# A change to a kernel

A Trainium2 kernel in raw Bass. Each change is traced through the code before it is run; then its result is given, and at the end why.

## The inputs

From the reference program:

~~~python
D_MODEL = 1024
BATCH = 1
SEQ = 512
DEPTH = 1
N_Q_HEADS = 8
N_KV_HEADS = 2
HEAD_DIM = 64
ATTN_WIDTH = N_Q_HEADS * HEAD_DIM
WINDOW = 128
BLOCK = 128
CONV_WIDTH = D_MODEL - ATTN_WIDTH
CONV_K = 3
QKV_COLS = (N_Q_HEADS + 2 * N_KV_HEADS) * HEAD_DIM
IN_COLS = QKV_COLS + 3 * CONV_WIDTH
N_EXPERTS = 32
TOP_K = 4
D_FF = D_MODEL
SWIGLU_ALPHA = 1.702
SWIGLU_LIMIT = 7.0
MOE_BLOCK = 128
EPS = 1e-5
kernel_name = "hymba_conv_swa_sink_alibi_moe"
_drawn_inputs = setup_inputs
def setup_inputs(seed: int = 0) -> dict:
    key = jax.random.key(seed)
    ks = jax.random.split(key, 16)
    f32 = jnp.float32
    nrm = lambda k, shape, scale: jax.random.normal(k, shape, f32) * scale
    return {
        'x': nrm(ks[0], (BATCH, SEQ, D_MODEL), 1.0),
        'g_mix': 1.0 + nrm(ks[1], (DEPTH, D_MODEL), 0.02),
        'w_in': nrm(ks[2], (DEPTH, D_MODEL, IN_COLS), D_MODEL ** -0.5),
        'conv_w': nrm(ks[3], (DEPTH, CONV_K, CONV_WIDTH), CONV_K ** -0.5),
        'sinks': nrm(ks[4], (DEPTH, N_Q_HEADS), 0.5),
        'g_attn_out': 1.0 + nrm(ks[5], (DEPTH, ATTN_WIDTH), 0.02),
        'g_conv_out': 1.0 + nrm(ks[6], (DEPTH, CONV_WIDTH), 0.02),
        'w_out': nrm(ks[7], (DEPTH, D_MODEL, D_MODEL), D_MODEL ** -0.5),
        'g_ffn': 1.0 + nrm(ks[8], (DEPTH, D_MODEL), 0.02),
        'w_router': nrm(ks[9], (DEPTH, D_MODEL, N_EXPERTS), D_MODEL ** -0.5),
        'b_router': nrm(ks[10], (DEPTH, N_EXPERTS), 0.01),
        'w1': nrm(ks[11], (DEPTH, N_EXPERTS, D_MODEL, 2 * D_FF), D_MODEL ** -0.5),
        'b1': nrm(ks[12], (DEPTH, N_EXPERTS, 2 * D_FF), 0.02),
        'w2': nrm(ks[13], (DEPTH, N_EXPERTS, D_FF, D_MODEL), D_FF ** -0.5),
        'b2': nrm(ks[14], (DEPTH, N_EXPERTS, D_MODEL), 0.02),
        'g_final': 1.0 + nrm(ks[15], (D_MODEL,), 0.02),
    }
def setup_inputs(seed=0):
    import zlib
    import numpy as np
    out = dict(_drawn_inputs(seed))
    spreads = {}
    factors = {'b1': 6.77, 'b2': 7.859, 'g_final': 2.865}
    for name, (base, spread) in spreads.items():
        noise = np.random.default_rng([zlib.crc32(name.encode()), seed]).standard_normal(out[name].shape)
        drawn = base * np.exp(spread * noise) if base else spread * noise
        out[name] = __import__('jax').numpy.asarray(drawn.astype(out[name].dtype))
    for name, factor in factors.items():
        out[name] = (out[name] * factor).astype(out[name].dtype)
    return out
~~~

## The kernel

This version passes the check below. Parts that the changes do not touch are left out, as marked.

~~~python
from contextlib import ExitStack
import concourse.bass as bass
from concourse import mybir
F32 = mybir.dt.float32
F32R = mybir.dt.float32r
BF16 = mybir.dt.bfloat16
I32 = mybir.dt.int32
U32 = mybir.dt.uint32
ALU = mybir.AluOpType
ACT = mybir.ActivationFunctionType
AX_X = mybir.AxisListType.X
P = 128
D = 1024
SEQ = 512
TB = SEQ // P
KT = D // P
HEADS, KV_HEADS, HD = 8, 2, 64
GRP = HEADS // KV_HEADS
AW = HEADS * HD
CW = D - AW
CT = CW // P
CONV_K = 3
QKV = (HEADS + 2 * KV_HEADS) * HD
CONV_COLS = 3 * CW
QKV_TILES = QKV // P
# ... lines 26 to 69 left out
def layer_kernel(nc, x, g_mix, w_in, conv_w, sinks, g_attn_out, g_conv_out, w_out,
                 g_ffn, w_router, b_router, w1, b1, w2, b2, g_final, out):
    ctx = ExitStack()
    with ctx:
# ... lines 74 to 77 left out
        def sem(name):
            return ctx.enter_context(nc.semaphore(name))
# ... lines 80 to 84 left out
        xnT_lo = sb_r("xnT_lo", [P, TB, KT, P], nc.sbuf_base - TB * D * 4)
# ... lines 86 to 96 left out
        xnT_hi = sb_r("xnT_hi", [P, KT, SEQ], nc.sbuf_base - KT * SEQ * 4)
# ... lines 98 to 121 left out
        ones_bf = sb("ones_bf", [P, P], BF16)
# ... lines 123 to 175 left out
        ps = ctx.enter_context(nc.psum_tensor("ps", [P, 8, 512], F32))
        w_conv_sb = ring1[:, 0:KT * CONV_COLS].rearrange("p (k c) -> p k c", k=KT)
        w_lo_qkv = ring2_r[:, 0:KT * QKV].rearrange("p (k c) -> p k c", k=KT)
        w_lo_conv = ring1_r[:, 0:KT * CONV_COLS].rearrange("p (k c) -> p k c", k=KT)
        def weight_tile(m):
            if m < QKV_TILES:
                c0 = (AW, 0, P, 2 * P, 3 * P, AW + P)[m]
                raw, low, at = w_qkv_sb, w_lo_qkv, KT * QKV + (m % 2) * KT * P
            else:
                n, part = (m - QKV_TILES) // 3, (m - QKV_TILES) % 3
                c0 = (1, 2, 0)[part] * CW + n * P
                raw, low, at = w_conv_sb, w_lo_conv, ((n % 2) * 3 + part) * KT * P
            return raw[:, :, c0:c0 + P], low[:, :, c0:c0 + P], ring2_r[:, at:at + KT * P].rearrange("p (k c) -> p k c", k=KT)
# ... lines 189 to 191 left out
        w_qkv_sb = ring2[:, 0:KT * QKV].rearrange("p (k c) -> p k c", k=KT)
# ... lines 193 to 200 left out
        kT = mixer[:, 8 * SEQ:10 * SEQ].rearrange("p (g t) -> p g t", g=KV_HEADS)
        v_sb = mixer[:, 10 * SEQ:11 * SEQ].rearrange("p (t d) -> p t d", t=TB)
        c_gate = mixer[:, 11 * SEQ:12 * SEQ]
        attnT = qT
        mixT_hi = xnT_hi
        attnT_lo = mixer_r[:, 0, :].rearrange("p (c t) -> p c t", c=CT)
        convT_lo = mixer_r[:, 1, :].rearrange("p (c t) -> p c t", c=CT)
        attn_sq, attn_sqs, conv_y = (early[:, n * SEQ:(n + 1) * SEQ] for n in range(3))
        u_pad = early[:, 3 * SEQ:]
        upper = scores[:, HEADS // 2:, :].rearrange("p h s -> p (h s)")
        h2_tiles = h2_dram.rearrange("(t p) n -> t p n", p=P)
        bias_parts = ((bias_raw, 0), (upper[0:3 * E, :], 2 * FF))
        onehot = upper[:, 0:TB * TOPK * E].rearrange("p (t k e) -> p t k e", t=TB, k=TOPK)
        picked = upper[:, TB * TOPK * E:].rearrange("p (t k e) -> p t k e", t=TB, k=TOPK)
        gathered = scores[:, 0:HEADS // 2, :].rearrange("p h s -> p (h s)")
        gated_y = normed
        def ring(r, n=1):
            if r < PER:
                return ring_a[:, r:r + n, :]
# ... lines 220 to 225 stand in the diff
        def width(view, big):
            return view[:, 0:HALF * KT + (QUARTER * KT if big else 0)]
        B_GLU, B_BOTH, B_LIN, B_Y, B_T = 0, 1, 2, 4, 6
# ... lines 229 to 235 stand in the diff
        dve_step, act_step, pool_step = sem("dve_step"), sem("act_step"), sem("pool_step")
        consts_ready, alibi_ready, biases_ready = sem("consts_ready"), sem("alibi_ready"), sem("biases_ready")
        std_ready, xn_ready, xn_turned = sem("std_ready"), sem("xn_ready"), sem("xn_turned")
        xn_hi, xn_lo = sem("xn_hi"), sem("xn_lo")
        tile_hi, tile_lo = sem("tile_hi"), sem("tile_lo")
        k_ready, k_doubled = sem("k_ready"), sem("k_doubled")
        proj_done, proj_act, proj_dve = sem("proj_done"), sem("proj_act"), sem("proj_dve")
        scores_done, scores_read = sem("scores_done"), sem("scores_read")
        negmax_ready, exp_done = sem("negmax_ready"), sem("exp_done")
        part_done, c_ready, u_ready, conv_read = sem("part_done"), sem("c_ready"), sem("u_ready"), sem("conv_read")
        convy_ready, sq_ready, convT_ready = sem("convy_ready"), sem("sq_ready"), sem("convT_ready")
        probs_turned, pT_act, pT_dve = sem("probs_turned"), sem("pT_act"), sem("pT_dve")
        vT_ready, vT_turned, probs_ready = sem("vT_ready"), sem("vT_turned"), sem("probs_ready")
        pv_done, osq_ready, o_ready, osqs_ready, csqs_ready = sem("pv_done"), sem("osq_ready"), sem("o_ready"), sem("osqs_ready"), sem("csqs_ready")
        sums_done, gstd_ready = sem("sums_done"), sem("gstd_ready")
        wout_hi, wout_lo, mix_hi, mix_lo = sem("wout_hi"), sem("wout_lo"), sem("mix_hi"), sem("mix_lo")
        oproj_done, x2_half, std2_ready, h2_ready = sem("oproj_done"), sem("x2_half"), sem("std2_ready"), sem("h2_ready")
        h2_turned, h2_stored, tokens_ready = sem("h2_turned"), sem("h2_stored"), sem("tokens_ready")
        h2T_a, h2T_b = sem("h2T_a"), sem("h2T_b")
        logits_done, wrt_ready, negtop_ready, gexp_ready = sem("logits_done"), sem("wrt_ready"), sem("negtop_ready"), sem("gexp_ready")
        chosen_ready, rank_done, entries_ready = sem("chosen_ready"), sem("rank_done"), sem("entries_ready")
        pick_ready, tok_summed, sort_ready, order_done, order_ready = sem("pick_ready"), sem("tok_summed"), sem("sort_ready"), sem("order_done"), sem("order_ready")
# ... lines 258 to 300 left out
                run(i, i % 2)
        def overflow_count(eng):
            eng.wait_ge(ovf_in, 32)
            return eng.value_load(ovf_row[0:1, 2:3], min_val=0, max_val=MAX_OVERFLOW)
        def overflow_blocks(eng, n_ovf, run, finish=None):
            with eng.If(n_ovf > 0):
                with eng.Fori(0, MAX_OVERFLOW) as o:
                    with eng.If(n_ovf > o):
                        run(o, o + E)
                if finish:
                    finish()
        @block.sync
        def _(sp):
# ... lines 314 to 324 stand in the diff
                    sp.dma_start(upper[g * E:(g + 1) * E, :], b2[0]).then_inc(bias2_in, 16)
                for k in range(KT):
                    sp.dma_start(w_conv_sb[:, k, :], w_in_v[:, k, QKV:]).then_inc(conv_in, 16)
                for odd in range(2):
                    sp.dma_start(sink_b[:, odd * HEADS // 2:(odd + 1) * HEADS // 2],
                                 sinks[0].rearrange("(a b) -> b a", b=2)[odd].partition_broadcast(P)).then_inc(small_in, 16)
                sp.dma_start(g_attn[:, :], g_attn_out[0].rearrange("(c p) -> p c", p=P)).then_inc(small_in, 16)
                sp.dma_start(conv_wc[:, :, :], conv_w[0].rearrange("w (c p) -> p w c", p=P)).then_inc(small_in, 16)
                sp.dma_start(g_conv[:, :], g_conv_out[0].rearrange("(c p) -> p c", p=P)).then_inc(small_in, 16)
                sp.dma_start(gain_ffn[:, :], g_ffn[0].partition_broadcast(P)).then_inc(small_in, 16)
                sp.dma_start(w_rt[:, :, :], w_router[0].rearrange("(k p) e -> p k e", p=P)).then_inc(small_in, 16)
                sp.dma_start(b_rt[:, :], b_router[0].partition_broadcast(P)).then_inc(small_in, 16)
                sp.dma_start(gain_col[:, :], g_ffn[0].rearrange("(k p) -> p k", p=P)).then_inc(small_in, 16)
            sp.wait_ge(xn_ready, TB)
            sp.dma_start(gain_a[:, :], g_final.partition_broadcast(P)).then_inc(gfinal_in, 16)
            sp.wait_ge(k_ready, 2)
            sp.dma_start(kT[HD:P, 0, :], kT[0:HD, 0, :]).then_inc(k_doubled, 16)
            sp.dma_start(kT[0:HD, 1, :], kT[HD:P, 1, :]).then_inc(k_doubled, 16)
# ... lines 343 to 345 left out
            sp.wait_ge(part_done, 3 * (CT - 1))
            for c in W_OUT_EARLY:
                load_w_out(c, wout_early)
            for part, c in enumerate(W_OUT_LATE):
                sp.wait_ge(part_done, 3 * (CT - 1) + part + 1)
                load_w_out(c, wout_last if part else wout_late)
# ... lines 352 to 378 left out
            sp.wait_ge(part_done, 3 * CT)
# ... lines 380 to 422 left out
                    load_row(k)
            overflow_blocks(sp, n_ovf, load_overflow, finish_overflow)
            sp.wait_ge(all_scattered, 1)
            load_row(TOPK - 1)
            for t in range(TB):
                sp.wait_ge(fin_ready, t + 1)
                sp.dma_start(out[0, t * P:(t + 1) * P, :], y_rows(0, t)).then_inc(out_written, 16)
            sp.wait_ge(out_written, 16 * TB)
        @block.tensor
        def _(pe):
            mm = pe.matmul
            def turn_rows(src, bank):
                for k in range(KT):
# ... lines 436 to 467 stand in the diff
                    pe.wait_ge(proj_dve, 3)
                    pe.wait_ge(proj_act, 2)
                    pe.wait_ge(k_doubled, 32)
                if n and not g:
                    pe.wait_ge(u_ready, n)
                if n and g:
                    pe.wait_ge(conv_read, n)
                for j in range(2):
                    for odd in range(2):
                        h, half = GRP * g + 2 * j + odd, odd * HD
                        ins = mm(ps[:, 2 * g + odd, j * 2 * P + k0 * P:(j + 1) * 2 * P],
                                 qT[half:half + HD, h // 2, n * P:(n + 1) * P],
                                 kT[half:half + HD, g, (n - 1 + k0) * P:(n + 1) * P], start=True, stop=True)
# ... lines 481 to 491 left out
            def attend(n):
# ... lines 493 to 498 left out
                    pe.wait_ge(o_ready, n - 1)
                for g in range(KV_HEADS):
                    for kb in range(k0, 2):
                        for odd in range(2):
                            at = odd * (HEADS // 2) + 2 * g
                            ins = mm(ps[odd * HD:(odd + 1) * HD, 6 + n % 2, 2 * g * P:2 * (g + 1) * P],
                                     v_sb[:, n - 1 + kb, g * HD:(g + 1) * HD], probsT[:, at:at + 2, kb, :],
                                     start=(kb == k0), stop=(kb == 1))
                            if g == KV_HEADS - 1 and kb == 1:
                                ins.then_inc(pv_done, 1)
            scores_of(0, 0)
            scores_of(0, 1)
            pe.wait_ge(vT_ready, 1)
            for t in range(TB):
# ... lines 513 to 522 stand in the diff
                pe.wait_ge(probs_ready, n + 1)
                turn_probs(n, 0)
                turn_probs(n, 1)
                if n < TB - 1:
                    scores_of(n + 1, 0)
                turn_probs(n, 2)
                turn_probs(n, 3)
                if n < TB - 1:
                    scores_of(n + 1, 1)
            def out_parts(t, n, k):
                half, c = k // CT, k % CT
                rows, chunk = slice(t * P, (t + 1) * P), n * CT + k // 2
                return (ps[:, 2 * (t % 2) + half, :], mixT_hi[:, k, rows], (attnT_lo, convT_lo)[half][:, c, rows],
                        w_out_hi[:, W_OUT_PLACES[chunk], k % 2, :], w_out_lo[:, chunk, k % 2, :])
            def high_high(t):
                pe.wait_ge(mix_hi, t + 1)
                for k in range(KT):
                    if t == 0 and k % 2 == 0:
                        pe.wait_ge(wout_hi, k // 2 + 1)
                    bank, high, _, w_high, _ = out_parts(t, 0, k)
                    mm(bank, high, w_high, start=(k % CT == 0), stop=False)
            def low_high(t):
                pe.wait_ge(mix_lo, t + 1)
                for k in range(KT):
                    bank, _, low, w_high, _ = out_parts(t, 0, k)
                    mm(bank, low, w_high, start=False, stop=False)
            def high_low(t):
                for k in range(KT):
                    if t == 0 and k % 2 == 0:
                        pe.wait_ge(wout_lo, k // 2 + 1)
                    bank, high, _, _, w_low = out_parts(t, 0, k)
                    ins = mm(bank, high, w_low, start=False, stop=(k % CT == CT - 1))
# ... lines 555 to 565 left out
            def out_proj(t, n, amid=None):
# ... lines 567 to 571 left out
                for k in range(KT):
                    if amid and k == CT:
                        amid()
                    bank, high, low, w_high, w_low = out_parts(t, n, k)
                    mm(bank, high, w_high, start=(k % CT == 0), stop=False)
                    mm(bank, high, w_low, start=False, stop=False)
                    ins = mm(bank, low, w_high, start=False, stop=(k % CT == CT - 1))
                ins.then_inc(oproj_done, 1)
            def group_sums():
                pe.wait_ge(osqs_ready, TB)
                pe.wait_ge(csqs_ready, 1)
                for half, src in enumerate((attn_sqs, conv_sq[:, 0, :])):
                    for t in range(TB):
                        ins = mm(ps[:, 4, half * TB + t:half * TB + t + 1], src[:, t * P:(t + 1) * P], ones_col[:, :],
# ... lines 586 to 595 left out
            def keep_busy(count):
                for _ in range(count):
                    mm(ps[:, 3, :], bias_sel[:, 0, :], bias_split[:, 0:512], start=True, stop=True)
            def router(t):
# ... lines 600 to 608 left out
                for k in range(KT):
                    ins = mm(logits, xnT[:, k, t * P:(t + 1) * P], w_rt[:, k, :],
                             start=(k == 0), stop=(k == KT - 1))
                ins.then_inc(logits_done, 1)
            def rank(t):
# ... lines 614 to 619 left out
                ins = mm(own, earlier[:, :], chosen[:, t, :], start=True, stop=(t == 0))
                if t:
                    ins = mm(own, ones_bf[:, :], chosen_cum[:, t, :], start=False, stop=True)
# ... lines 623 to 626 left out
            def w1_bias(big, parity):
                for b, at in ((B_GLU, 0), (B_LIN, FF)):
                    for half in range(2):
                        mm(ps[half * HALF:(half + 1) * HALF, b, :], bias_sel[:, parity, half * HALF:(half + 1) * HALF],
                           bias_split[:, at + half * 512:at + (half + 1) * 512], start=True, stop=False)
                for q in range(4 if big else 0):
                    mm(ps[q * QUARTER:(q + 1) * QUARTER, B_BOTH, :], bias_sel[:, parity, q * QUARTER:(q + 1) * QUARTER],
# ... lines 634 to 659 left out
            for e in range(2):
                for t in range(TB):
                    for part in range(2):
                        ins = mm(ps[:, 5, e:e + 1], pick[:, e, t, :], tok_value[:, t, part:part + 1],
                                 start=(t == 0 and part == 0), stop=(t == TB - 1 and part == 1))
            ins.then_inc(tok_summed, 1)
            mm(ps[0:E, 4, 0:1], chosen_cum[:, TB, :], ones_bf[:, 0:1], start=True, stop=True)
            mm(ps[0:E, 4, E:2 * E], ones_bf[:, 0:E], chosen_cum[:, TB, :], start=True, stop=True).then_inc(counts_done, 1)
# ... lines 668 to 672 left out
            mm(ps[0:1, 5, 2 * E:3 * E], expert_no[:, :], in_place[:, :], start=True, stop=True)
            mm(ps[0:3 * E, 5, 3 * E:4 * E], ident_bf[:, :, :].rearrange("e s f -> e (s f)"), in_place[:, :], start=True, stop=True)
            mm(ps[:, 5, 4 * E:6 * E], ones_bf[0:E, :], diag[:, :, :].rearrange("e s f -> e (s f)"), start=True, stop=True).then_inc(order_done, 1)
            keep_busy(5)
            pe.wait_ge(nb_ready, 1)
            mm(ps[0:OVF_ROWS, 4, 6 * E:7 * E], ovf_nb16[:, :], upto[:, :], start=True, stop=True)
            mm(ps[0:OVF_ROWS, 4, 7 * E:8 * E], ovf_nb16[:, :], ident_bf[:, 0, :], start=True, stop=True).then_inc(prefix_done, 1)
# ... lines 680 to 709 left out
            def w1_product(big, parity, slot, x_of, amid=None):
                for k0 in range(0, KT, GROUP):
                    if k0 and amid:
                        amid()
                    for k in range(k0, k0 + GROUP):
                        r, done, value = slot(k)
                        pe.wait_ge(done, value)
                        for b, at in ((B_GLU, 0), (B_LIN, FF)):
                            for half in range(2):
                                ins = mm(ps[half * HALF:(half + 1) * HALF, b, :], x_of(k)[0], ring(r)[:, 0, at + half * 512:at + (half + 1) * 512],
# ... lines 720 to 722 left out
                    for k in range(k0, k0 + GROUP if big else k0):
                        w = ring(slot(k)[0])[:, 0, :]
                        for q in range(4):
                            mm(ps[q * QUARTER:(q + 1) * QUARTER, B_BOTH, :], x_of(k)[1], quarter_cols(w, q),
                               start=False, stop=(k == KT - 1), tile_position=(0, q * QUARTER)).then_inc(slot_used, 1 + q // 2)
            def w2_product(big, parity, slot, bank):
                for half in range(2):
                    mm(ps[half * HALF:(half + 1) * HALF, bank, :], bias_sel[:, parity, half * HALF:(half + 1) * HALF],
                       bias_split[:, 2 * FF + half * 512:2 * FF + (half + 1) * 512], start=True, stop=False).then_inc(w2_begun, 1 if big else 3)
                for q in range(4 if big else 0):
                    mm(ps[q * QUARTER:(q + 1) * QUARTER, bank + 1, 0:256], bias_sel[:, parity, q * QUARTER:(q + 1) * QUARTER],
# ... lines 734 to 736 left out
                for at in range(0, len(steps), GROUP):
                    for s, j in steps[at:at + GROUP]:
# ... lines 739 to 741 left out
                        for half in range(2):
                            ins = mm(ps[half * HALF:(half + 1) * HALF, bank, :], actT[:, s % 2 * W2_K + j, s // 2 * HALF:(s // 2 + 1) * HALF],
# ... lines 744 to 746 left out
                    for s, j in steps[at:at + GROUP if big else at]:
                        for q in range(4):
                            ins = mm(ps[q * QUARTER:(q + 1) * QUARTER, bank + 1, 0:256], actT[:, 4 + j, s * QUARTER:(s + 1) * QUARTER],
# ... lines 750 to 753 left out
            def third_sums():
                pe.wait_ge(pick_ready, 3 * TB)
                for t in range(TB):
                    for part in range(2):
                        ins = mm(ps[:, 3, 0:1], pick[:, 0, t, :], tok_value[:, t, part:part + 1],
# ... lines 759 to 770 left out
            def second_product(i, parity, bank):
                pe.wait_ge(actT_ready, 2 * (i + 1))
                w2_product(BIG[i], parity, lambda k: (w2_slot(i, k) % RING, *arrived[w2_slot(i, k)]), bank)
# ... lines 774 to 801 left out
                pe.wait_ge(actT_ready, i * 2 + 2)
                w2_product(True, 0, lambda k: slot(KT + k), B_Y)
            overflow_blocks(pe, overflow_count(pe), overflow)
        @block.vector
        def _(dve):
            v = nc.vector
            chain = [0]
            def then(ins):
                chain[0] += 1
                ins.then_inc(dve_step, 1)
                dve.wait_ge(dve_step, chain[0])
            def norm(src, dst, gain, std_col, r_col, done):
                then(v.reciprocal(stat[:, r_col:r_col + 1], stat[:, std_col:std_col + 1]))
                return v.scalar_tensor_tensor(out=dst, in0=src, scalar=stat[:, r_col:r_col + 1], in1=gain,
                                              op0=ALU.mult, op1=ALU.mult).then_inc(done, 1)
            def low_tile(m):
                dve.wait_ge(tile_hi, m + 1)
                raw, low, high = weight_tile(m)
                v.tensor_tensor(low, raw, high.bitcast(F32), ALU.subtract).then_inc(tile_lo, 1)
            def low_xn(t):
                for b in range(2):
                    dve.wait_ge(xn_hi, 2 * t + b + 1)
                    half = slice(4 * b, 4 * b + 4)
                    v.tensor_tensor(xnT_lo[:, t, half, :], ps[:, 2 * t + b, :].rearrange("p (k t) -> p k t", k=4),
                                    xnT_hi[:, half, t * P:(t + 1) * P].bitcast(F32), ALU.subtract).then_inc(xn_lo, 1)
            v.memset(u_pad[:, 0:CONV_K - 1], 0.0)
            then(v.memset(chosen_cum[:, 0, :], 0.0))
            dve.wait_ge(gains_in, 16)
            for t in range(TB):
                dve.wait_ge(std_ready, t + 1)
# ... lines 832 to 840 stand in the diff
                dve.wait_ge(bias_hi, part + 1)
                v.tensor_tensor(bias_split[E:2 * E, cols], raw[E:2 * E, :], bias_split[E:2 * E, cols], ALU.subtract)
                v.tensor_tensor(raw[2 * E:3 * E, :], raw[2 * E:3 * E, :], bias_split[2 * E:3 * E, cols], ALU.subtract).then_inc(bias_res, 1)
            def bias_low(part):
                raw, at = bias_parts[part]
                cols = slice(at, at + raw.shape[1])
# ... lines 847 to 856 stand in the diff
            bias_rest(0)
            low_tile(3)
            bias_low(0)
            dve.wait_ge(proj_done, 3)
            v.tensor_copy(qT[:, 1, :], ps[:, 6, :]).then_inc(proj_dve, 1)
            low_tile(4)
            bias_rest(1)
            low_tile(5)
            bias_low(1)
            dve.wait_ge(proj_done, 5)
            v.tensor_copy(qT[:, 3, :], ps[:, 4, :]).then_inc(proj_dve, 1)
            def attended(n):
                dve.wait_ge(osq_ready, n + 1)
                v.tensor_tensor(attnT[:, :, n * P:(n + 1) * P], ps[:, 6 + n % 2, :].rearrange("p (c t) -> p c t", c=CT),
                                g_attn[:, :].unsqueeze(2).to_broadcast([P, CT, P]), ALU.mult).then_inc(o_ready, 1)
                v.tensor_reduce(attn_sqs[:, n * P:(n + 1) * P], attn_sq[:, :].rearrange("p (c t) -> p t c", c=CT), AX_X, ALU.add).then_inc(osqs_ready, 1)
            def biased_scores(n, g):
# ... lines 874 to 877 left out
                if n:
                    by_group = [at.rearrange("p (o g j) s -> p g o (j s)", o=2, g=KV_HEADS)[:, g, :, :] for at in (scores, alibi)]
                    then(v.scalar_tensor_tensor(out=by_group[0], in0=ps[:, 2 * g:2 * g + 2, :],
                                                scalar=HD ** -0.5, in1=by_group[1], op0=ALU.mult, op1=ALU.add))
                else:
                    for odd in range(2):
                        at = slice(odd * GRP + 2 * g, odd * GRP + 2 * g + 2)
                        ins = v.scalar_tensor_tensor(out=scores[:, at, P:], in0=ps[:, 2 * g + odd, :].rearrange("p (j s) -> p j s", j=2)[:, :, P:],
                                                     scalar=HD ** -0.5, in1=alibi[:, at, P:], op0=ALU.mult, op1=ALU.add)
                    then(ins)
                dve.sem_inc(scores_read, 1)
# ... lines 889 to 899 left out
            v.tensor_tensor(w_rt[:, :, :], w_rt[:, :, :], gain_col[:, :].unsqueeze(2).to_broadcast([P, KT, E]), ALU.mult).then_inc(wrt_ready, 1)
            for n in range(TB):
                k0 = 0 if n else 1
                s0 = k0 * P
                if n == 0:
                    low_tile(QKV_TILES)
                    biased_scores(0, 0)
                    low_tile(QKV_TILES + 1)
                    low_tile(QKV_TILES + 2)
# ... lines 909 to 913 left out
                if n < TB - 1:
                    for part in range(3):
                        low_tile(QKV_TILES + 3 * (n + 1) + part)
# ... lines 917 to 922 left out
                v.tensor_tensor(scores[:, :, s0:], scores[:, :, s0:], smax[:, 5, :].unsqueeze(2).to_broadcast([P, HEADS, 2 * P - s0]),
                                ALU.mult).then_inc(probs_ready, 1)
                dve.wait_ge(c_ready, n + 1)
                dve.wait_ge(part_done, 3 * n + 2)
                then(v.tensor_tensor(u_pad[:, CONV_K - 1:], c_gate, ps[:, 1, :], ALU.mult))
# ... lines 928 to 936 left out
                dve.wait_ge(part_done, 3 * n + 3)
# ... lines 938 to 981 left out
            def select(t):
# ... lines 983 to 990 left out
                then(v.tensor_tensor(onehot[:, t, :, :], iota_e[:, :].unsqueeze(1).to_broadcast([P, TOPK, E]),
                                     top_e[:, t, :].unsqueeze(2).to_broadcast([P, TOPK, E]), ALU.is_equal))
# ... lines 993 to 1062 left out
            v.tensor_copy(ovf_nb16[:, :], col[BLOCKS].to_broadcast([E, OVF_ROWS])).then_inc(nb_ready, 1)
# ... lines 1064 to 1071 left out
            def pick_third():
                chosen_ranks, masked = (picked.rearrange("p t k e -> p (t k e)")[:, n * TB * E:(n + 1) * TB * E].rearrange("p (t e) -> p t e", t=TB) for n in range(2))
                then(v.scalar_tensor_tensor(out=chosen_ranks, in0=chosen[:, :, :], scalar=-1024.0, in1=ranks[:, :, :], op0=ALU.mult, op1=ALU.add))
                then(v.scalar_tensor_tensor(out=masked, in0=where[:, 0:E].unsqueeze(1).to_broadcast([P, TB, E]), scalar=float(PICKED - 1),
# ... lines 1076 to 1082 left out
            def list_entries():
# ... lines 1084 to 1098 left out
                then(v.scalar_tensor_tensor(out=ranks[:, :, :], in0=ranks[:, :, :], scalar=float(E), in1=by_place.to_broadcast([P, TB, E]),
                                            op0=ALU.mult, op1=ALU.add))
                then(v.tensor_tensor(picked[:, :, :, :], onehot[:, :, :, :], ranks[:, :, :].unsqueeze(2).to_broadcast([P, TB, TOPK, E]), ALU.mult))
                then(v.tensor_reduce(row_f[:, :, :], picked[:, :, :, :], AX_X, ALU.add))
                then(v.tensor_copy(row_i[:, :, :], row_f[:, :, :]))
                then(v.tensor_tensor(picked[:, :, :, :].rearrange("p t k e -> p (t k) e"), onehot[:, :, :, :].rearrange("p t k e -> p (t k) e"),
                                     by_place.to_broadcast([P, TB * TOPK, E]), ALU.mult))
                then(v.tensor_reduce(row_f[:, :, :], picked[:, :, :, :], AX_X, ALU.add))
                then(v.tensor_tensor(smaller[:, :, :, :], row_f[:, :, :].unsqueeze(3).to_broadcast([P, TB, TOPK, TOPK]),
                                     row_f[:, :, :].unsqueeze(2).to_broadcast([P, TB, TOPK, TOPK]), ALU.is_gt))
                then(v.tensor_reduce(row_f[:, :, :], smaller[:, :, :, :], AX_X, ALU.add))
                v.tensor_tensor(entry[:, :, :, 0:1].rearrange("p t k w -> p t (k w)"), row_f[:, :, :], first_row[:, :].unsqueeze(2).to_broadcast([P, TB, TOPK]),
# ... lines 1111 to 1196 left out
                if t:
                    last_norm(t - 1)
            last_norm(TB - 1)
        @block.scalar
        def _(act):
            a = nc.scalar
            chain = [0]
            def then(ins):
                chain[0] += 1
                ins.then_inc(act_step, 1)
                act.wait_ge(act_step, chain[0])
            def row_std(src, junk, n, total, col, done):
                then(a.activation(junk, src, ACT.Square, accum_out=stat[:, total:total + 1]))
                a.activation(stat[:, col:col + 1], stat[:, total:total + 1], ACT.Sqrt, scale=1.0 / n, bias=eps_col[:, :]).then_inc(done, 1)
# ... lines 1211 to 1218 stand in the diff
                    act.wait_ge(conv_in, 16 * KT)
                    act.wait_ge(proj_done, QKV_TILES)
                elif m >= QKV_TILES + 6:
                    act.wait_ge(part_done, 3 * ((m - QKV_TILES) // 3 - 1))
                raw, _, high = weight_tile(m)
                a.activation(high, raw, ACT.Copy).then_inc(tile_hi, 1)
            def high_xn(t):
                act.wait_ge(xn_turned, t + 1)
                for b in range(2):
                    a.activation(xnT_hi[:, 4 * b:4 * b + 4, t * P:(t + 1) * P], ps[:, 2 * t + b, :].rearrange("p (k t) -> p k t", k=4),
                                 ACT.Copy).then_inc(xn_hi, 1)
            act.wait_ge(consts_ready, 1)
            load_sqrt()
            waste = probsT[:, 0:4, :, :].rearrange("p h k s -> p (h k s)")
# ... lines 1233 to 1241 stand in the diff
                act.wait_ge((bias1_in, bias2_in)[part], 48)
                a.activation(bias_split[:, at:at + raw.shape[1]], raw, ACT.Copy).then_inc(bias_hi, 1)
            def bias_middle(part):
# ... lines 1245 to 1251 stand in the diff
            act.wait_ge(proj_done, 2)
            a.activation(qT[:, 0, :], ps[:, 5, :], ACT.Copy).then_inc(proj_act, 1)
            high_tile(3)
            bias_middle(0)
            high_tile(4)
            bias_high(1)
            act.wait_ge(proj_done, 4)
            a.activation(qT[:, 2, :], ps[:, 7, :], ACT.Copy).then_inc(proj_act, 1)
            high_tile(5)
            bias_middle(1)
            act.wait_ge(proj_done, 6)
            a.activation(c_gate, ps[:, 5, :], ACT.Copy).then_inc(vT_ready, 1)
            act.sem_inc(proj_act, 1)
            for part in range(3):
                high_tile(QKV_TILES + part)
            act.wait_ge(vT_turned, 1)
            a.activation(v_sb, ps[:, 6, :].rearrange("p (t d) -> p t d", t=TB), ACT.Copy).then_inc(proj_act, 1)
# ... lines 1269 to 1273 left out
            def high_w_out(order):
                if order == 0:
                    act.wait_ge(wout_early, 16 * len(W_OUT_EARLY))
                    act.wait_ge(biases_ready, 2)
                elif order == 2:
                    act.wait_ge(scores_read, 2 * TB)
                elif order == 3:
                    act.wait_ge(wout_late, 16)
                elif order == 4:
                    act.wait_ge(part_done, 3 * CT)
                elif order == 6:
                    act.wait_ge(wout_last, 16 * 2)
                c = W_OUT_ORDER[order]
                a.activation(w_out_hi[:, W_OUT_PLACES[c], :, :], w_out_sb[:, c, :, :], ACT.Copy).then_inc(wout_hi, 1)
            def high_mix(t):
# ... lines 1289 to 1291 left out
                a.activation(mixT_hi[:, 0:CT, rows], attnT[:, :, rows], ACT.Copy)
                a.activation(mixT_hi[:, CT:KT, rows], convT[:, :, rows], ACT.Copy).then_inc(mix_hi, 1)
            for n in range(TB):
                k0 = 0 if n else 1
                if n < TB - 1:
                    for part in range(3):
                        high_tile(QKV_TILES + 3 * (n + 1) + part)
                else:
                    high_w_out(0)
                    high_w_out(1)
                act.wait_ge(negmax_ready, n + 1)
                for h in range(HEADS):
                    a.activation(scores[:, h, k0 * P:], scores[:, h, k0 * P:], ACT.Exp, bias=smax[:, 2, h:h + 1],
                                 accum_out=smax[:, 4, h:h + 1])
                a.activation(esink[:, :], smax[:, 3, :], ACT.Exp).then_inc(exp_done, 1)
# ... lines 1307 to 1313 stand in the diff
                    high_w_out(2)
                for at in (0, 2):
                    c = TURNS[at]
                    act.wait_ge(probs_turned, GRP * n + at + 1)
                    if at == 0 and n >= 1:
                        act.wait_ge(pv_done, 2 * n)
                    a.activation(probsT[:, 2 * c:2 * c + 2, k0:2, :],
                                 ps[:, 4, :].rearrange("p (h k t) -> p h k t", h=2, k=2)[:, :, k0:2, :], ACT.Copy).then_inc(pT_act, 1)
                act.wait_ge(convy_ready, n + 1)
                a.activation(conv_sq[:, n, :], conv_y[:, :], ACT.Square).then_inc(sq_ready, 1)
            high_w_out(3)
            high_mix(0)
            high_mix(1)
# ... lines 1327 to 1333 left out
            def turned_h2(t):
                act.wait_ge(h2_turned, t + 1)
                a.activation(xnT[:, 0:4, t * P:(t + 1) * P], ps[:, TURN_BANKS[t], :].rearrange("p (k t) -> p k t", k=4),
                             ACT.Copy).then_inc(h2T_a, 1)
# ... lines 1338 to 1362 left out
            def turned(out, big, done):
                a.activation(out[:, 0:4, :], ps[:, B_T, :].rearrange("p (c t) -> p c t", c=4), ACT.Copy).then_inc(done, 1 if big else 2)
                if big:
                    a.activation(out[:, 4:6, :], ps[:, B_T + 1, 0:2 * P].rearrange("p (c t) -> p c t", c=2), ACT.Copy).then_inc(done, 1)
            def turned_rows(i, big):
                act.wait_ge(rows_turned, i + 1)
                if isinstance(i, int) and i < PICKED:
                    for b in range(2):
                        a.activation(rowsT[:, 4 * b:4 * b + 4, :], ps[:, B_T + b, 0:4 * MANY].rearrange("p (k t) -> p k t", k=4), ACT.Copy).then_inc(rows_ready, 1)
# ... lines 1372 to 1381 left out
            def gated(big, parity, bank, gates):
                if big:
                    a.activation(gated_y[:, parity, 512:768], ps[:, bank + 1, 0:256], ACT.Copy, scale=gates[:, QUARTERS, 1:2].bitcast(F32))
                a.activation(gated_y[:, parity, 0:512], ps[:, bank, :], ACT.Copy, scale=gates[:, HALVES, 1:2].bitcast(F32)).then_inc(y_ready, 1)
            def result(i, parity, bank):
# ... lines 1387 to 1391 left out
                gated(BIG[i], parity, bank, slots[:, 0:2, i, :])
# ... lines 1393 to 1422 left out
        def _(pool):
# ... lines 1424 to 1426 left out
                chain[0] += 1
                ins.then_inc(pool_step, 1)
                pool.wait_ge(pool_step, chain[0])
            def keep_unless_zero(view, base, pattern, mult, fill):
                return g.affine_select(out=view, in_=view, compare_op=ALU.not_equal, fill=fill, base=base,
                                       pattern=pattern, channel_multiplier=mult)
            g.memset(eps_col[:, :], EPS)
            g.memset(ones_col[:, :], 1.0)
            g.memset(ones_bf[:, :], 1.0)
            g.memset(earlier[:, :], 1.0)
            g.memset(upto[:, :], 1.0)
            g.memset(ident_bf[:, :, :], 0.0)
            g.memset(expert_sel[:, :], 0.0)
# ... lines 1440 to 1445 stand in the diff
                                 pattern=[[-1, 2 * P]], channel_multiplier=1))
            then(g.affine_select(out=alibi[:, 0, :], in_=alibi[:, 0, :], compare_op=ALU.is_gt, fill=NEG, base=0,
                                 pattern=[[1, 2 * P]], channel_multiplier=-1))
            for h in range(HEADS - 1, -1, -1):
                then(g.tensor_scalar(alibi[:, h, :], alibi[:, 0, :], 2.0 ** (-8.0 * (place_head(h) + 1) / HEADS), None, ALU.mult))
            pool.sem_inc(alibi_ready, 1)
            g.dma_start(list_dram.rearrange("(p r) w -> p (r w)", p=P), list_fill).then_inc(list_written, 16)
            for s in range(3):
                then(keep_unless_zero(ident_bf[:, s, :], 0, [[-1, E]], 1, 1.0))
            then(g.affine_select(out=earlier[:, :], in_=earlier[:, :], compare_op=ALU.is_gt, fill=0.0, base=0,
                                 pattern=[[1, P]], channel_multiplier=-1))
            then(g.affine_select(out=upto[:, :], in_=upto[:, :], compare_op=ALU.is_ge, fill=0.0, base=0,
                                 pattern=[[1, E]], channel_multiplier=-1))
# ... lines 1459 to 1484 left out
            def select(parity, place):
                g.tensor_copy(bias_sel[:, parity, :], expert_sel[:, place].to_broadcast([3 * E, P])).then_inc(cur_ready, 1)
# ... lines 1487 to 1622 left out
~~~

## The check

Each version is built for the chip and then run in the instruction-level simulator with its race detector on. The run must end, and the outputs must be finite and agree with the reference within bounds. A version can fail by a data race, a semaphore race, a deadlock, NaN or inf, wrong values, a read of memory that it has not written, or a refusal by the build. The simulator fills memory that was never written with NaN and refuses most reads of bytes that still belong to an earlier tile. The race detector takes semaphore waits and drains, with what follows from them, as order. Queue order serves between TensorE's matmuls and transposes, except in the row-tile case below; on another engine it does not order a compute instruction's write after an earlier compute instruction's read, whatever the distance. It also counts as data races, when nothing orders them, two engines on one PSUM bank and 32-partition quadrant, reads included; two matmuls from different row tiles of one tiling mode into one bank and quadrant; and two Pool instructions in which different Q7 cores both read or both write the same 16 partitions, the cores being counted from each operand's start partition. A wait on an engine's compute instruction covers its earlier compute instructions. Most reads of SBUF or PSUM bytes last written under another tensor's name are refused, padding included.

## Change 1, to the kernel above

~~~diff
--- before.py
+++ after.py
@@ -220,6 +220,8 @@
             if r < PER + RING_B:
                 return ring_b[:, r - PER:r - PER + n, :]
             return ring_c[:, r - PER - RING_B:r - PER - RING_B + n, :]
+        def gate_bank(n):
+            return 0 if n else 7
         def y_rows(k, t):
             return ring(ROWS_AT + 2 * k, 2).rearrange("p j (h n) -> p (j h) n", h=TB // 2)[:, t, :]
         X_SUM, X_STD, X_R, A_STD, C_STD, H_SUM, H_STD, H_R, F_SUM, F_STD, F_R = range(0, 11 * TB, TB)
@@ -229,7 +231,7 @@
         ps_glu = ps[:, B_GLU:B_BOTH + 1, :].rearrange("p b n -> p (b n)")
         x_in = [sem(f"x_in{t}") for t in range(TB)]
         gains_in, small_in = sem("gains_in"), sem("small_in")
-        qkv_in, conv_in, wout_early, wout_late, wout_last = sem("qkv_in"), sem("conv_in"), sem("wout_early"), sem("wout_late"), sem("wout_last")
+        kv_in, q_in, conv_in, wout_early, wout_late, wout_last = sem("kv_in"), sem("q_in"), sem("conv_in"), sem("wout_early"), sem("wout_late"), sem("wout_last")
         bias1_in, bias2_in, gfinal_in = sem("bias1_in"), sem("bias2_in"), sem("gfinal_in")
         bias_hi, bias_mid, bias_res = sem("bias_hi"), sem("bias_mid"), sem("bias_res")
         slot_in = {r: sem(f"slot_in{r}") for r in range(0, RING, 2)}
@@ -314,11 +316,13 @@
             with nc.allow_non_contiguous_dma(reason="small parameter columns"):
                 for t in range(TB):
                     sp.dma_start(X[:, t, :], x[0, t * P:(t + 1) * P, :]).then_inc(x_in[t], 16)
-                    if t == 0:
+                    if t == 1:
                         sp.dma_start(gain_a[:, :], g_mix[0].partition_broadcast(P)).then_inc(gains_in, 16)
                 w_in_v = w_in[0].rearrange("(k p) c -> p k c", p=P)
+                for k in range(0, KT, 4):
+                    sp.dma_start(w_qkv_sb[:, k:k + 4, AW:QKV], w_in_v[:, k:k + 4, AW:QKV]).then_inc(kv_in, 16)
                 for k in range(0, KT, 2):
-                    sp.dma_start(w_qkv_sb[:, k:k + 2, :], w_in_v[:, k:k + 2, 0:QKV]).then_inc(qkv_in, 16)
+                    sp.dma_start(w_qkv_sb[:, k:k + 2, 0:AW], w_in_v[:, k:k + 2, 0:AW]).then_inc(q_in, 16)
                 for g in range(3):
                     sp.dma_start(bias_raw[g * E:(g + 1) * E, :], b1[0]).then_inc(bias1_in, 16)
                 for g in range(3):
@@ -436,32 +440,46 @@
                     ins = pe.transpose(ps[:, bank + k // 4, (k % 4) * P:(k % 4 + 1) * P],
                                        src[:, k * P:(k + 1) * P], ident[:, :])
                 return ins
+            def run_in(count):
+                for _ in range(count):
+                    mm(ps[:, 7, :], ones_bf[:, :], ones_bf[:, 0:1].to_broadcast([P, 512]), start=True, stop=True)
             pe.wait_ge(consts_ready, 1)
+            run_in(15)
             for t in range(TB):
                 pe.wait_ge(xn_ready, t + 1)
                 turn_rows(normed[:, t % 2, :], 2 * t).then_inc(xn_turned, 1)
+                if t < TB - 1:
+                    run_in(2)
             def project(m, bank, done):
                 pe.wait_ge(tile_hi, m + 1)
                 _, low, high = weight_tile(m)
+                def rows_low(last):
+                    if m == 0:
+                        pe.wait_ge(xn_lo, 2 * TB)
+                    for k in range(KT):
+                        ins = mm(ps[:, bank, :], high[:, k, :], xnT_lo[:, :, k, :], start=False, stop=(last and k == KT - 1))
+                    return ins
+                def weights_low(last):
+                    pe.wait_ge(tile_lo, m + 1)
+                    for k in range(KT):
+                        ins = mm(ps[:, bank, :], low[:, k, :], xnT_hi[:, k, :], start=False, stop=(last and k == KT - 1))
+                    return ins
                 for k in range(KT):
                     mm(ps[:, bank, :], high[:, k, :], xnT_hi[:, k, :], start=(k == 0), stop=False)
-                if m == 0:
-                    pe.wait_ge(xn_lo, 2 * TB)
-                for k in range(KT):
-                    mm(ps[:, bank, :], high[:, k, :], xnT_lo[:, :, k, :], start=False, stop=False)
-                pe.wait_ge(tile_lo, m + 1)
-                for k in range(KT):
-                    ins = mm(ps[:, bank, :], low[:, k, :], xnT_hi[:, k, :], start=False, stop=(k == KT - 1))
+                if m:
+                    rows_low(False)
+                    ins = weights_low(True)
+                else:
+                    weights_low(False)
+                    ins = rows_low(True)
                 if done:
                     ins.then_inc(done, 1)
             pe.wait_ge(xn_hi, 2 * TB)
-            pe.wait_ge(xn_lo, 2 * (TB - 1))
+            pe.wait_ge(xn_lo, 2)
             for m in range(QKV_TILES):
-                if m == 4:
-                    pe.wait_ge(proj_dve, 1)
                 if m == 5:
                     pe.wait_ge(proj_act, 1)
-                project(m, 4 + m % 4, proj_done)
+                project(m, 4 + m % 4 if m else 0, proj_done)
             def scores_of(n, g):
                 k0 = 0 if n else 1
                 if n == 0 and not g:
@@ -513,10 +531,13 @@
                 ins = pe.transpose(ps[:, 6, t * P:(t + 1) * P], c_gate[:, t * P:(t + 1) * P], ident[:, :])
             ins.then_inc(vT_turned, 1)
             for n in range(TB):
-                pe.wait_ge(scores_read, 2 * n + 1)
-                project(QKV_TILES + 3 * n, 0, part_done)
+                if n:
+                    pe.wait_ge(scores_read, 2 * n + 1)
+                project(QKV_TILES + 3 * n, gate_bank(n), part_done)
                 if n:
                     attend(n - 1)
+                else:
+                    pe.wait_ge(scores_read, 1)
                 project(QKV_TILES + 3 * n + 1, 1, part_done)
                 pe.wait_ge(scores_read, 2 * n + 2)
                 project(QKV_TILES + 3 * n + 2, 2, part_done)
@@ -832,9 +853,8 @@
                 if t >= 2:
                     dve.wait_ge(xn_turned, t - 1)
                 norm(X[:, t, :], normed[:, t % 2, :], gain_a[:, :], X_STD + t, X_R + t, xn_ready)
-                if t >= 1:
-                    low_xn(t - 1)
-            low_xn(TB - 1)
+            for t in range(TB - 1):
+                low_xn(t)
             def bias_rest(part):
                 raw, at = bias_parts[part]
                 cols = slice(at, at + raw.shape[1])
@@ -847,10 +867,11 @@
                 dve.wait_ge(bias_mid, part + 1)
                 v.tensor_tensor(bias_split[2 * E:3 * E, cols], raw[2 * E:3 * E, :], bias_split[2 * E:3 * E, cols], ALU.subtract).then_inc(biases_ready, 1)
             low_tile(0)
+            low_xn(TB - 1)
             low_tile(1)
             dve.wait_ge(proj_done, 1)
-            v.tensor_copy(kT[0:HD, 0, :], ps[0:HD, 4, :]).then_inc(k_ready, 1)
-            v.tensor_copy(kT[HD:P, 1, :], ps[HD:P, 4, :]).then_inc(k_ready, 1)
+            v.tensor_copy(kT[0:HD, 0, :], ps[0:HD, 0, :]).then_inc(k_ready, 1)
+            v.tensor_copy(kT[HD:P, 1, :], ps[HD:P, 0, :]).then_inc(k_ready, 1)
             dve.wait_ge(k_ready, 2)
             dve.sem_inc(proj_dve, 1)
             low_tile(2)
@@ -1211,8 +1232,8 @@
             def load_sqrt():
                 a.activation(table_use[:, :], eps_col[:, :], ACT.Sqrt)
             def high_tile(m):
-                if m == 0:
-                    act.wait_ge(qkv_in, 16 * KT // 2)
+                if m == 1:
+                    act.wait_ge(q_in, 16 * KT // 2)
                 elif 2 <= m < QKV_TILES:
                     act.wait_ge(proj_done, m - 1)
                 elif m == QKV_TILES:
@@ -1233,9 +1254,7 @@
             for t in range(TB):
                 act.wait_ge(x_in[t], 16)
                 row_std(X[:, t, :], waste, D, X_SUM + t, X_STD + t, std_ready)
-                if t >= 2:
-                    high_xn(t - 2)
-            for t in range(TB - 2, TB):
+            for t in range(TB):
                 high_xn(t)
             def bias_high(part):
                 raw, at = bias_parts[part]
@@ -1245,7 +1264,6 @@
                 raw, at = bias_parts[part]
                 act.wait_ge(bias_res, part + 1)
                 a.activation(bias_split[2 * E:3 * E, at:at + raw.shape[1]], raw[2 * E:3 * E, :], ACT.Copy).then_inc(bias_mid, 1)
-            high_tile(0)
             high_tile(1)
             high_tile(2)
             bias_high(0)
@@ -1307,7 +1325,7 @@
                 act.wait_ge(part_done, 3 * n + 1)
                 if n >= 1:
                     act.wait_ge(u_ready, n)
-                a.activation(c_gate, ps[:, 0, :], ACT.Copy).then_inc(c_ready, 1)
+                a.activation(c_gate, ps[:, gate_bank(n), :], ACT.Copy).then_inc(c_ready, 1)
                 if n >= 1:
                     square_attended(n - 1)
                 if n == TB - 1:
@@ -1440,6 +1458,9 @@
             then(g.memset(ident[:, :], 0.0))
             then(keep_unless_zero(ident[:, :], 0, [[-1, P]], 1, 1.0))
             pool.sem_inc(consts_ready, 1)
+            first_raw, _, first_high = weight_tile(0)
+            pool.wait_ge(kv_in, 16 * 2)
+            g.tensor_copy(first_high, first_raw).then_inc(tile_hi, 1)
             g.iota(alibi[:, 0, :], [[1, 2 * P]], base=-P, channel_multiplier=-1, allow_small_or_imprecise_dtypes=True)
             then(g.memset(list_fill, UNUSED))
             then(g.affine_select(out=alibi[:, 0, :], in_=alibi[:, 0, :], compare_op=ALU.is_ge, fill=NEG, base=P,
~~~

### Trace

1. Hunks in order.
- `gate_bank(n)`: PSUM bank 7 for n=0, bank 0 otherwise.
- `qkv_in` becomes `kv_in` and `q_in`.
- SP loads: `gain_a` goes after x tile 1. The K/V columns AW:QKV arrive in two DMAs on `kv_in` (32 in all), and the Q columns 0:AW in four on `q_in` (64).
- PE: `run_in` writes bank 7 from `ones_bf`. `project` swaps its low passes for m=0. The `xn_lo` wait drops to 2, the m==4 wait on `proj_dve` goes, and tile 0 uses bank 0.
- PE loop: the first gate product uses `gate_bank(0)`, and the wait `scores_read` 1 moves behind it.
- DVE: `low_xn` is regrouped, with t=3 after `low_tile(0)`. kT is copied from bank 0.
- ACT: `high_tile(0)` goes, `high_tile(1)` waits `q_in`, `high_xn` follows all `row_std` calls, and `c_gate` is read from `gate_bank(n)`.
- Pool: waits `kv_in` 32, copies tile 0's high part, increments `tile_hi`.

2. Loads. The K/V loop is `range(0, KT, 4)`, so k=0 and 4, two DMAs and 32 on `kv_in`; Pool waits `16 * 2`. The Q loop has k=0,2,4,6, so 64; ACT waits `16 * KT // 2` = 64. Both waits ask for the full totals. Tile 0 has c0=AW, inside K/V; tiles 1 to 4 have c0 0, 128, 256, 384, inside Q; tile 5 has c0=AW+P, in K/V. The column coverage is right. `gain_a` still has its `dve.wait_ge(gains_in, 16)`. The moved DMA closes there.

3. `run_in`. `ones_bf` is set by `g.memset(ones_bf[:, :], 1.0)`, ahead of `pool.sem_inc(consts_ready, 1)`, which follows a `then` wait on a later Pool instruction; that wait covers the memset. PE waits `consts_ready` first. Bank 7 is overwritten by the t=3 transposes (banks 6 and 7), and `run_in` is not called after t=3. Could a `run_in` write meet a reader of bank 7? `high_xn(3)` and `low_xn(3)` read it only from `xn_turned` 4 on, after the last `run_in`, and the same engine issued both. Closed.

4. Bank 0 for tile 0. `turn_rows` for t=0 used banks 0 and 1. ACT's reads are covered by `xn_hi` 8; DVE's by `xn_lo` 2, which is `low_xn(0)`'s two increments, all from DVE in order. Tile 1 goes to bank 5, last read by `low_xn(2)`. By then `rows_low` for m=0 has waited `xn_lo` 8, so every transpose bank is free. Tile 4 in bank 4 is then the bank's first projection, so the removed `proj_dve` wait has nothing left to protect. Tile 5 reuses bank 5 after `proj_act` 1, the copy of tile 1.

5. Does the swapped order deadlock? DVE does `low_xn(0..2)`, then `low_tile(0)`, then `low_xn(3)`. PE for m=0 needs `tile_hi` 1, `xn_hi` 8, `xn_lo` 2, then `tile_lo` 1, then `xn_lo` 8. `low_tile(0)` needs only `tile_hi` 1, which Pool supplies after `kv_in`. `high_xn` needs `xn_turned`, and that needs `xn_ready`, fed by ACT's `row_std` calls, which now all come first. `norm` for t=2 and 3 needs `xn_turned` 1 and 2, which PE gives. No cycle appears. The start and stop flags also hold: high-high starts, and the final pass stops, in both orders.

6. Bank 0 after tile 0. DVE's kT copies read `ps[0:HD, 0, :]` and `ps[HD:P, 0, :]`, then `proj_dve` gets 1. `scores_of(0, 0)` writes banks 0 and 1 after `proj_dve` 3. Ordered.

7. Bank 7 for the first gate product. Its previous content is tile 3, which ACT reads into `qT[:, 2, :]` for `proj_act` 2; PE has waited for 2 in `scores_of(0, 0)`. Bank 1 for the second product is protected by `pe.wait_ge(scores_read, 1)` in the else branch. `attend(1)` is the next writer of bank 7, at n=2. ACT's `c_gate` read for n=0 precedes its probability copies on `pT_act` in the same queue; the turning code's wait on them is in lines left out. That piece cannot be closed by printed lines alone, but the wrapped `c_ready` chain into `u_pad`, then `u_ready`, reaches PE through `pe.wait_ge(u_ready, n)` in `scores_of(1, 0)`, if line 928's neighbourhood increments it after the `then` multiply. No failure is shown here.

8. The Pool copy and its increment. `first_high` is `ring2_r` at KT*QKV, and `first_raw` is in SBUF, so Pool may reach both; the Trainium skill bars Pool only from PSUM. Now the count of `tile_hi`. Formerly ACT made every increment: `high_tile(0)`, `high_tile(1)` and so on, in queue order, so value m+1 meant tiles 0..m. Now Pool gives one increment, `g.tensor_copy(first_high, first_raw).then_inc(tile_hi, 1)`, and ACT gives one for tile 1 with no wait between them.

9. Is ACT's tile 1 increment ordered behind Pool's? Before it, ACT waits `consts_ready` 1, which Pool raises before its copy; `x_in`; `xn_turned`; and `q_in` 64. None follows from the copy. `q_in` is issued on SP after the K/V DMAs, but `q_in` 64 does not imply Pool's copy, which comes later than `kv_in` 32. So ACT can take `tile_hi` from 0 to 1.

10. Who is misled? PE in `project(0)` runs `pe.wait_ge(tile_hi, m + 1)`, which is 1, and DVE in `low_tile(0)` runs `dve.wait_ge(tile_hi, m + 1)`, also 1. Either increment meets them. If ACT's comes first, PE and DVE read slot 0 of `ring2_r` before Pool has written it. ACT's later tiles are behind `proj_done` 1, but that itself rests on the ambiguous wait. At tile 1 the value 2 does need both increments, so only the waits for 1 are exposed. The event is a wait that increments from two unordered engines can meet.

11. Would the timing hide it? Pool's copy may well finish before the Q load and ACT's work, so values could come out right in one run. The detector judges order, though, and no line orders the two increments. The consequence on `first_high` is an unordered read and write as well, but it follows from the semaphore.

12. Weighing. Bank moves, load counts and deadlock checks close, apart from one hidden `pT_act`/`u_ready` wait. The fault met first is the two-engine `tile_hi`: wait value 1 can be met by Pool's tile 0 or ACT's tile 1. A semaphore race is the forecast; a data race on tile 0's high part is the second choice.

Verdict before the run: it fails with a semaphore race (chance of passing: 6 in 100).

### Result

The version failed with a semaphore race.

~~~text
SemaphoreRace: Activation (I-8160) increments semaphore 138:tile_hi from 1 to 2 and is not ordered after DVE (I-7002)'s wait for it >= 1, which can be met by Pool (I-8823) (incremented it to 1) and also by this update: on hardware the wait may pass after either.
~~~

## Trying a fix

Steps 8 to 10 found it: Pool's I-8823 takes `tile_hi` to 1, Activation's I-8160 takes it to 2, and DVE's I-7002 waits for 1. `high_tile(1)` must follow Pool's increment; a wait there serves both `low_tile(0)` and `project(0)`.

~~~diff
--- before.py
+++ after.py
@@ -1235,4 +1235,5 @@
                 if m == 1:
                     act.wait_ge(q_in, 16 * KT // 2)
+                    act.wait_ge(tile_hi, 1)
                 elif 2 <= m < QKV_TILES:
                     act.wait_ge(proj_done, m - 1)
~~~

ACT's first increment of `tile_hi` now follows Pool's, which the waits for 1 count, so only Pool can meet them; later values come from ACT in queue order. Pool's copy needs only `kv_in` 32, so the added wait closes no cycle. It also orders tile 5's K/V columns for ACT. The remaining risk is a second fault behind the first, in the moved banks or in left-out lines that alias `ring2_r`. Chance of passing: 86 in 100.

The patched version passed the check.

The run confirms that ordering Activation's increment behind Pool's clears the race; the patched version was not run on a chip. The patch cures the fault and gives up the overlap of Pool's tile 0 copy with ACT's tile 1 copy.

"must follow Pool's increment" is too strong: following the waits for 1 would also serve. "needs only `kv_in` 32" omits Pool's own earlier `then` waits, which add no cycle.

## Why change 1 failed

The rule for a `>=` wait is that an increment which the wait did not count, but which could meet it in place of one that it counted, must be ordered after that wait, or after the increments that it counted. The simulator's race message applies it. In the passing kernel one engine made all of these increments, tile 0 before tile 1 in its queue.

A chip would be exposed too: with ACT first, DVE and PE could read `first_high` before the copy. Such a bad read was not run.

The trace in hindsight. Steps 8 to 10 decided it, by the real cause.

Step 10 is false in "the value 2 does need both increments, so only the waits for 1 are exposed". With Pool late, ACT's tile 1 gives 1, which lets `low_tile(0)` and `project(0)` run. `proj_done` 1 then frees `high_tile(2)`, and ACT alone makes 2. So the wait for 2 could also be met without Pool.

Step 7 is false in "cannot be closed by printed lines alone", and step 12 repeats it. ACT's `high_tile(12)` follows its `c_gate` read for n=0 in its queue, and PE's `project(12)` waits for `tile_hi` 13, which needs that tile's increment, before `attend(1)` writes bank 7. The unordered access to `first_high` that step 11 names goes with the same wait, since the value 1 can then come from Pool alone.

To carry over. When one item of a counted sequence moves to another engine but keeps incrementing the old semaphore, check whether the remaining engine's increments can meet a wait that counts on the moved item's increment. If they can, order them after that increment or after the waits that count on it, or give that item a semaphore of its own and renumber the other waits.
